# Pool-mixer mask construction spread across the modulation loop, and clearing of the expert accumulator moved into the expert-choice phase

A Trainium2 kernel in raw Bass, reviewed for correctness before it was run.

## The reference

~~~python
import functools
import jax, jax.numpy as jnp
from jax import lax
import numpy as np
D_MODEL = 1024
BATCH = 1
SEQ = 128
DEPTH = 1
DEC_BATCH = 1
DEC_SEQ = 2048
PAST_LEN = 256
GRID_W = 64
NA_HEAD_DIM = 64
NA_WIDTH = D_MODEL // 2
NA_HEADS = NA_WIDTH // NA_HEAD_DIM
NA_KH_MAX = 8
NA_KW = 16
NA_QB = 16
NA_KC = min(GRID_W, NA_QB + NA_KW)
HG_DK = 64
HG_DV = 64
HG_WIDTH = D_MODEL // 4
HG_HEADS = HG_WIDTH // HG_DK
HG_CHUNK = 64
POOL_WINDOWS = (2, 4, 8, 16)
POOL_GROUPS = len(POOL_WINDOWS)
POOL_WIDTH = D_MODEL // 4
POOL_GROUP_DIM = POOL_WIDTH // POOL_GROUPS
MIX_WIDTH = NA_WIDTH + HG_WIDTH + POOL_WIDTH
IN_WIDTH = 3 * NA_WIDTH + 5 * HG_WIDTH + POOL_WIDTH
N_EXPERTS = 16
EXPERT_FF = 1024
EC_CAPACITY_FACTOR = 2
CTX_BLOCK = 128
EPS = 1e-6
NEG_BIG = -1e30
kernel_name = 'hybrid_na_hgrn2_pool_ec_diffusion_step'
def rms_norm(x, g):
    xf = x.astype(jnp.float32)
    y = xf * lax.rsqrt(jnp.mean(jnp.square(xf), axis=-1, keepdims=True) + EPS)
    return (y * g.astype(jnp.float32)).astype(x.dtype)
def _modulation(cond, ada_w_l, ada_b_l):
    m = jax.nn.silu(cond) @ ada_w_l + ada_b_l
    return jnp.split(m[:, None, :], 6, axis=-1)
def _split_proj(p):
    sizes = [NA_WIDTH] * 3 + [HG_WIDTH] * 5 + [POOL_WIDTH]
    return jnp.split(p, np.cumsum(sizes)[:-1].tolist(), axis=-1)
def _dense_ctx_attention(q, k, v):
    B, M, H, hd = q.shape
    nb = M // CTX_BLOCK
    qb = (q * hd ** -0.5).reshape(B, nb, CTX_BLOCK, H, hd).swapaxes(0, 1)
    def blk(qi):
        s = jnp.einsum('bqhd,bmhd->bhqm', qi, k).astype(jnp.float32)
        p = jax.nn.softmax(s, axis=-1).astype(v.dtype)
        return jnp.einsum('bhqm,bmhd->bqhd', p, v)
    o = lax.map(blk, qb)
    return o.swapaxes(0, 1).reshape(B, M, H * hd)
def _na_col_tables():
    nqb = GRID_W // NA_QB
    qc = np.arange(nqb)[:, None] * NA_QB + np.arange(NA_QB)[None]
    kstart = np.clip(np.arange(nqb) * NA_QB - NA_KW // 2, 0, GRID_W - NA_KC)
    kc = kstart[:, None] + np.arange(NA_KC)[None]
    ws = np.clip(qc - NA_KW // 2, 0, GRID_W - NA_KW)
    mask = (kc[:, None, :] >= ws[..., None]) & (kc[:, None, :] < ws[..., None] + NA_KW)
    dc = np.clip(kc[:, None, :] - qc[..., None] + NA_KW - 1, 0, 2 * NA_KW - 2)
    return kc, mask, dc
def _na_latent(q, k, v, ctx_k, ctx_v, rpb):
    B, N, H, hd = q.shape
    rows = N // GRID_W
    kh = min(NA_KH_MAX, rows)
    nqb = GRID_W // NA_QB
    col_idx, mask, dc_idx = _na_col_tables()
    mask = jnp.asarray(mask)[:, :, None, :]
    qg = (q * hd ** -0.5).reshape(B, rows, nqb, NA_QB, H, hd)
    kg = k.reshape(B, rows, GRID_W, H, hd)
    vg = v.reshape(B, rows, GRID_W, H, hd)
    bias_c = rpb[:, :, dc_idx]
    def row_fn(r):
        rs = jnp.clip(r - kh // 2, 0, rows - kh)
        k_rows = lax.dynamic_slice_in_dim(kg, rs, kh, axis=1)[:, :, col_idx]
        v_rows = lax.dynamic_slice_in_dim(vg, rs, kh, axis=1)[:, :, col_idx]
        q_r = lax.dynamic_index_in_dim(qg, r, axis=1, keepdims=False)
        dr_idx = rs + jnp.arange(kh) - r + NA_KH_MAX - 1
        bias = jnp.take(bias_c, dr_idx, axis=1).transpose(0, 2, 3, 1, 4)
        s_loc = jnp.einsum('bjqhd,bijkhd->bhjqik', q_r, k_rows).astype(jnp.float32) + bias
        s_loc = jnp.where(mask, s_loc, NEG_BIG)
        s_ctx = jnp.einsum('bjqhd,bmhd->bhjqm', q_r, ctx_k).astype(jnp.float32)
        n_loc = kh * NA_KC
        s = jnp.concatenate([s_loc.reshape(B, H, nqb, NA_QB, n_loc), s_ctx], axis=-1)
        p = jax.nn.softmax(s, axis=-1).astype(v.dtype)
        p_loc = p[..., :n_loc].reshape(B, H, nqb, NA_QB, kh, NA_KC)
        o = (jnp.einsum('bhjqik,bijkhd->bjqhd', p_loc, v_rows)
             + jnp.einsum('bhjqm,bmhd->bjqhd', p[..., n_loc:], ctx_v))
        return o.reshape(B, GRID_W, H * hd)
    o = lax.map(row_fn, jnp.arange(rows))
    return o.swapaxes(0, 1).reshape(B, N, H * hd)
def _hgrn_gate(f_lin, lb):
    B, N, _ = f_lin.shape
    log_f = jnp.logaddexp(jnp.log(lb), jnp.log1p(-lb) + jax.nn.log_sigmoid(f_lin.astype(jnp.float32)))
    k = -jnp.expm1(log_f)
    return k.reshape(B, N, HG_HEADS, HG_DK), log_f.reshape(B, N, HG_HEADS, HG_DK)
def _hgrn_chunk_scan(q, k, v, log_f, s0):
    B, N, H, DK = q.shape
    DV = v.shape[-1]
    nc = N // HG_CHUNK
    def to_chunks(a):
        return a.reshape(B, nc, HG_CHUNK, H, a.shape[-1]).swapaxes(0, 1)
    causal = jnp.tril(jnp.ones((HG_CHUNK, HG_CHUNK), dtype=bool))[None, :, :, None, None]
    def step(S, inp):
        qc, kc, vc, lf = inp
        b = jnp.cumsum(lf, axis=1)
        diff = b[:, :, None] - b[:, None, :]
        decay = jnp.exp(jnp.where(causal, diff, -jnp.inf))
        a = jnp.einsum('bthk,bshk,btshk->bhts', qc, kc, decay)
        o = (jnp.einsum('bhts,bshv->bthv', a, vc)
             + jnp.einsum('bthk,bhkv->bthv', qc * jnp.exp(b), S))
        b_last = b[:, -1]
        S_new = (jnp.exp(b_last)[..., None] * S
                 + jnp.einsum('bshk,bshv->bhkv', kc * jnp.exp(b_last[:, None] - b), vc))
        return S_new, o
    s_fin, o = lax.scan(step, s0, (to_chunks(q), to_chunks(k), to_chunks(v), to_chunks(log_f)))
    return o.swapaxes(0, 1).reshape(B, N, H, DV), s_fin
def _pool_mixer(a, pool_w_l, pool_scale_l):
    B, N, _ = a.shape
    af = a.astype(jnp.float32).reshape(B, N, POOL_GROUPS, POOL_GROUP_DIM)
    cs = jnp.pad(jnp.cumsum(af, axis=1), ((0, 0), (1, 0), (0, 0), (0, 0)))
    t = jnp.arange(N)
    pooled = []
    for gi, w in enumerate(POOL_WINDOWS):
        lo = jnp.clip(t - w // 2, 0, N)
        hi = jnp.clip(t + w // 2, 0, N)
        win_sum = cs[:, hi, gi] - cs[:, lo, gi]
        pooled.append(win_sum / (hi - lo).astype(jnp.float32)[:, None] - af[:, :, gi])
    p = jnp.stack(pooled, axis=2)
    y = jnp.einsum('bngc,gcd->bngd', p, pool_w_l.astype(jnp.float32)).reshape(B, N, POOL_WIDTH)
    return (y * pool_scale_l.astype(jnp.float32)).astype(a.dtype)
def _token_mixers(u, w_in_l, lb_l, hg_norm_l, pool_w_l, pool_scale_l, attend, s0_f, s0_b):
    B, N, _ = u.shape
    na_q, na_k, na_v, hg_q, hg_ff, hg_fb, hg_i, hg_g, pool_in = _split_proj(u @ w_in_l)
    def heads(a, h):
        return a.reshape(B, N, h, -1)
    k_na = heads(na_k, NA_HEADS)
    v_na = heads(na_v, NA_HEADS)
    o_na = attend(heads(na_q, NA_HEADS), k_na, v_na)
    q = heads(jax.nn.silu(hg_q.astype(jnp.float32)), HG_HEADS)
    v = heads(hg_i.astype(jnp.float32), HG_HEADS)
    k_f, lf_f = _hgrn_gate(hg_ff, lb_l[0])
    k_b, lf_b = _hgrn_gate(hg_fb, lb_l[1])
    o_f, s_f = _hgrn_chunk_scan(q, k_f, v, lf_f, s0_f)
    o_b, s_b = _hgrn_chunk_scan(q[:, ::-1], k_b[:, ::-1], v[:, ::-1], lf_b[:, ::-1], s0_b)
    o_hg = rms_norm(o_f + o_b[:, ::-1], hg_norm_l.reshape(HG_HEADS, HG_DV))
    o_hg = (o_hg * jax.nn.silu(heads(hg_g.astype(jnp.float32), HG_HEADS))).reshape(B, N, HG_WIDTH)
    o_pool = _pool_mixer(pool_in, pool_w_l, pool_scale_l)
    mix = jnp.concatenate([o_na, o_hg.astype(u.dtype), o_pool], axis=-1)
    return mix, k_na, v_na, s_f, s_b
def _expert_choice_ffn(u, w_router_l, w_gate_l, w_up_l, w_down_l):
    B, N, D = u.shape
    cap = EC_CAPACITY_FACTOR * N // N_EXPERTS
    aff = jax.nn.softmax(jnp.einsum('bnd,de->ben', u, w_router_l).astype(jnp.float32), axis=1)
    gate, idx = lax.top_k(aff, cap)
    xs = jax.vmap(lambda ub, ib: ub[ib])(u, idx)
    hid = jax.nn.silu(jnp.einsum('becd,edf->becf', xs, w_gate_l)) * jnp.einsum('becd,edf->becf', xs, w_up_l)
    out = jnp.einsum('becf,efd->becd', hid, w_down_l) * gate[..., None].astype(u.dtype)
    return jax.vmap(lambda ob, ib: jnp.zeros((N, D), ob.dtype).at[ib.reshape(-1)].add(ob.reshape(-1, D)))(out, idx)
def setup_inputs(seed: int = 0) -> dict:
    key = jax.random.key(seed)
    ks = jax.random.split(key, 24)
    D = D_MODEL
    def nrm(k, shape, s=1.0):
        return jax.random.normal(k, shape, jnp.float32) * s
    return {
        'x_prompt': nrm(ks[0], (BATCH, SEQ, D)),
        'x_sample': nrm(ks[1], (DEC_BATCH, DEC_SEQ, D)),
        'cache_na_k': nrm(ks[2], (DEC_BATCH, DEPTH, PAST_LEN, NA_HEADS, NA_HEAD_DIM)),
        'cache_na_v': nrm(ks[3], (DEC_BATCH, DEPTH, PAST_LEN, NA_HEADS, NA_HEAD_DIM)),
        'state_hgrn': nrm(ks[4], (DEC_BATCH, DEPTH, 2, HG_HEADS, HG_DK, HG_DV), 0.5),
        'c': nrm(ks[5], (DEC_BATCH, D)),
        'c_ctx': nrm(ks[6], (D,)),
        'ada_w': nrm(ks[7], (DEPTH, D, 6 * D), 0.5 * D ** -0.5),
        'ada_b': nrm(ks[8], (DEPTH, 6 * D), 0.02),
        'norm_pre_mix': 1.0 + nrm(ks[9], (DEPTH, D), 0.05),
        'norm_post_mix': 1.0 + nrm(ks[10], (DEPTH, D), 0.05),
        'norm_pre_ffn': 1.0 + nrm(ks[11], (DEPTH, D), 0.05),
        'norm_post_ffn': 1.0 + nrm(ks[12], (DEPTH, D), 0.05),
        'w_in': nrm(ks[13], (DEPTH, D, IN_WIDTH), D ** -0.5),
        'w_out': nrm(ks[14], (DEPTH, MIX_WIDTH, D), MIX_WIDTH ** -0.5),
        'na_rpb': nrm(ks[15], (DEPTH, NA_HEADS, 2 * NA_KH_MAX - 1, 2 * NA_KW - 1), 0.5),
        'hg_lb': nrm(ks[16], (DEPTH, 2, HG_WIDTH), 0.5),
        'hg_norm': 1.0 + nrm(ks[17], (DEPTH, HG_WIDTH), 0.05),
        'pool_w': nrm(ks[18], (DEPTH, POOL_GROUPS, POOL_GROUP_DIM, POOL_GROUP_DIM), POOL_GROUP_DIM ** -0.5),
        'pool_scale': 1.0 + nrm(ks[19], (DEPTH, POOL_WIDTH), 0.05),
        'w_router': nrm(ks[20], (DEPTH, D, N_EXPERTS), D ** -0.5),
        'w_gate': nrm(ks[21], (DEPTH, N_EXPERTS, D, EXPERT_FF), D ** -0.5),
        'w_up': nrm(ks[22], (DEPTH, N_EXPERTS, D, EXPERT_FF), D ** -0.5),
        'w_down': nrm(ks[23], (DEPTH, N_EXPERTS, EXPERT_FF, D), EXPERT_FF ** -0.5),
    }
def reference(x_prompt, x_sample, cache_na_k, cache_na_v, state_hgrn, c, c_ctx, ada_w, ada_b,
              norm_pre_mix, norm_post_mix, norm_pre_ffn, norm_post_ffn, w_in, w_out, na_rpb,
              hg_lb, hg_norm, pool_w, pool_scale, w_router, w_gate, w_up, w_down):
    lb_all = jnp.cumsum(jax.nn.softmax(hg_lb.astype(jnp.float32), axis=0), axis=0)
    lb_all = lb_all - lb_all[:1]
    def layer(x, cond, l, attend, s0_f, s0_b):
        sh1, sc1, g1, sh2, sc2, g2 = _modulation(cond, ada_w[l], ada_b[l])
        u = rms_norm(x, norm_pre_mix[l]) * (1 + sc1) + sh1
        mix, k, v, s_f, s_b = _token_mixers(u, w_in[l], lb_all[l], hg_norm[l], pool_w[l], pool_scale[l],
                                            attend, s0_f, s0_b)
        x = x + g1 * rms_norm(mix @ w_out[l], norm_post_mix[l])
        u = rms_norm(x, norm_pre_ffn[l]) * (1 + sc2) + sh2
        ff = _expert_choice_ffn(u, w_router[l], w_gate[l], w_up[l], w_down[l])
        x = x + g2 * rms_norm(ff, norm_post_ffn[l])
        return x, k, v, s_f, s_b
    x = x_prompt
    zero_state = jnp.zeros((x_prompt.shape[0], HG_HEADS, HG_DK, HG_DV), jnp.float32)
    ks, vs, sts = [], [], []
    for l in range(DEPTH):
        x, k, v, s_f, s_b = layer(x, c_ctx[None], l, _dense_ctx_attention, zero_state, zero_state)
        ks.append(k)
        vs.append(v)
        sts.append(jnp.stack([s_f, s_b], axis=1))
    y_prompt = x
    new_cache_na_k = jnp.stack(ks, axis=1)
    new_cache_na_v = jnp.stack(vs, axis=1)
    new_state_hgrn = jnp.stack(sts, axis=1).astype(x_prompt.dtype)
    x = x_sample
    for l in range(DEPTH):
        attend = functools.partial(_na_latent, ctx_k=cache_na_k[:, l], ctx_v=cache_na_v[:, l], rpb=na_rpb[l])
        x, _, _, _, _ = layer(x, c, l, attend,
                              state_hgrn[:, l, 0].astype(jnp.float32), state_hgrn[:, l, 1].astype(jnp.float32))
    y_sample = x
    return (y_prompt, y_sample, new_cache_na_k, new_cache_na_v, new_state_hgrn)
_drawn_inputs = setup_inputs
def setup_inputs(seed=0):
    import zlib
    import numpy as np
    out = dict(_drawn_inputs(seed))
    spreads = {}
    factors = {'state_hgrn': 34.782, 'norm_post_ffn': 4.116, 'hg_norm': 2.873}
    for name, (base, spread) in spreads.items():
        noise = np.random.default_rng([zlib.crc32(name.encode()), seed]).standard_normal(out[name].shape)
        drawn = base * np.exp(spread * noise) if base else spread * noise
        out[name] = __import__('jax').numpy.asarray(drawn.astype(out[name].dtype))
    for name, factor in factors.items():
        out[name] = (out[name] * factor).astype(out[name].dtype)
    return out
~~~

## The kernel before

This version passed the check below.

Parts that the change does not touch are left out, as marked.

~~~python
import numpy as np
import concourse.bass as bass
from concourse import mybir
from contextlib import ExitStack
F32 = mybir.dt.float32
F32R = mybir.dt.float32r
BF16 = mybir.dt.bfloat16
I32 = mybir.dt.int32
ALU = mybir.AluOpType
ACT = mybir.ActivationFunctionType
AX = mybir.AxisListType
P = 128
D = 1024
KD = D // P
N_LAT, N_CTX = 2048, 128
TILES = (N_LAT + N_CTX) // P
LAT_TILES = N_LAT // P
CTX_TILE = LAT_TILES
N_TOK = TILES * P
PAST = 256
HD = 64
NA_W, HG_W, POOL_W = 512, 256, 256
HGP_W = 5 * HG_W + POOL_W
IN_W = 3 * NA_W + HGP_W
EPS = 1e-6
E_N, FF = 16, 1024
CAP_LAT, CAP_CTX = 2 * N_LAT // E_N, 2 * N_CTX // E_N
NEG_BIG = -1e30
LAT, CTX = 0, 1
class Mem:
# ... lines 31 to 40 left out
    def sb(self, name, shape, dt=F32):
        return self.stack.enter_context(self.nc.sbuf_tensor(name, shape, dt))
    def ps(self, name, shape=(P, 512), dt=F32):
        return self.stack.enter_context(self.nc.psum_tensor(name, list(shape), dt))
    def sem(self, name):
        self.sems.append(self.nc.alloc_semaphore(name))
        return self.sems[-1]
def constants(nc, g):
    with Mem(nc) as m:
        s_fill = m.sem("const_fill")
        with nc.Block() as block:
            @block.gpsimd
            def _(pool):
                nc.gpsimd.memset(g.ident[:, :], 0.0).then_inc(s_fill, 1)
                nc.gpsimd.memset(g.ones[:, :], 1.0)
                nc.gpsimd.memset(g.eps[:, :], EPS)
# ... lines 57 to 59 left out
HG_MASKS = 12
POOL_MASKS = 24
MASKS = 2 * HG_MASKS + POOL_MASKS
def hg_masks(masks, rev):
    return masks[:, 0:6, :], masks[:, 6, :], masks[:, 7:12, :]
def fill_hg_masks(nc, masks, rev, link):
# ... lines 66 to 78 left out
    for l in range(5):
        S = P >> l
# ... lines 81 to 108 left out
WINDOWS = (2, 4, 8, 16)
def pool_masks(masks):
    G = len(WINDOWS)
    return (masks[:, 0:4 * G, :].rearrange("p (v w) t -> p v w t", v=4), masks[:, 4 * G:5 * G, :], masks[:, 5 * G:6 * G, :])
def fill_pool_bands(nc, masks, band, ti, link):
    _, prev, nxt = pool_masks(masks)
    def keep_if(ap, base, cm, step):
# ... lines 116 to 121 left out
        else:
            for gi, w in enumerate(WINDOWS):
                link(nc.gpsimd.memset(x[:, gi, :], 1.0 / w))
    for gi, w in enumerate(WINDOWS):
        r = w // 2
        keep_if(band[:, gi, :], r, 1, -1)
        keep_if(band[:, gi, :], r - 1, -1, 1)
        keep_if(prev[:, gi, :], r - P, 1, -1)
        keep_if(nxt[:, gi, :], r - 1 - P, -1, 1)
def fill_pool_cur(nc, g, masks, band, ti, tf, cnt, link):
    cur, _, _ = pool_masks(masks)
    link(nc.vector.tensor_copy(tf[:, :], ti[:, :]))
    for gi, w in enumerate(WINDOWS):
        r = w // 2
        link(nc.vector.tensor_scalar(cnt[:, 1, :], tf[:, :], float(r), float(w), ALU.add, ALU.min))
        link(nc.vector.tensor_scalar(cnt[:, 2, :], tf[:, :], -1.0, float(P + r), ALU.mult, ALU.add))
        link(nc.vector.tensor_scalar(cnt[:, 2, :], cnt[:, 2, :], float(w), None, ALU.min))
        link(nc.vector.scalar_tensor_tensor(out=cnt[:, 3, :], in0=cnt[:, 1, :], scalar=float(-w), in1=cnt[:, 2, :],
                                            op0=ALU.add, op1=ALU.add))
        link(nc.vector.reciprocal(cnt[:, 1:4, :], cnt[:, 1:4, :]))
        link(nc.vector.memset(cnt[:, 0, :], 1.0 / w))
        for v in range(4):
            link(nc.vector.tensor_tensor(cur[:, v, gi, :], band[:, gi, :], cnt[:, v, :], ALU.mult))
            link(nc.vector.tensor_tensor(cur[:, v, gi, :], cur[:, v, gi, :], g.ident[:, :], ALU.subtract))
def modulation(nc, g, a, gates, masks_d):
    CH = 512
    NCH = 6 * D // CH
    RING = 3
    with Mem(nc) as m:
        crow = m.sb("crow", [2 * KD, P])
        csil = m.sb("csil", [2 * KD, P])
        condT = m.sb("condT", [P, 2 * KD])
        nrow = m.sb("nrow", [2 * KD, P])
        normT = m.sb("normT", [P, 2 * KD])
        wada = m.sb("wada", [P, RING, KD, CH])
        brow = m.sb("brow", [1, 6 * D])
        mrow = m.sb("mrow", [2, 6 * D])
        pick = m.sb("pick", [2, 2, P])
        done = m.sb("masks_done", [P, 1])
        masks, band = m.sb("masks", [P, MASKS, P]), m.sb("pool_band", [P, len(WINDOWS), P])
        ti, tf, cnt = m.sb("pool_ti", [P, P], I32), m.sb("pool_tf", [P, P]), m.sb("pool_count", [P, 4, P])
        post = m.sb("post", [1, 2, D])
        gate = m.sb("mod_gate", [1, 2, 2, D])
        cps, nps = m.ps("cps"), m.ps("nps")
        tps = m.ps("tps")
        rps = [m.ps(f"rps{i}") for i in range(2)]
        bps = [m.ps(f"bps{i}") for i in range(2)]
        s_small, s_norm, s_post = m.sem("mod_small"), m.sem("mod_norm"), m.sem("mod_post")
# ... lines 170 to 179 left out
        with nc.Block() as block:
            @block.sync
            def _(sp):
# ... lines 183 to 185 left out
                for c in range(NCH):
                    if c >= RING:
                        sp.wait_ge(s_row, c - RING + 1)
                    sp.dma_start(wada[:, c % RING, :, :], wada_d[:, :, c * CH:(c + 1) * CH]).then_inc(s_w[c % RING], 16)
                    if c == 0:
                        sp.dma_start(nrow[0:KD, :], a["norm_pre_mix"][0].rearrange("(k p) -> k p", p=P)).then_inc(s_norm, 16)
                        sp.dma_start(nrow[KD:2 * KD, :], a["norm_pre_ffn"][0].rearrange("(k p) -> k p", p=P)).then_inc(s_norm, 16)
                        sp.dma_start(post[0:1, 0, :], a["norm_post_mix"]).then_inc(s_post, 16)
                        sp.dma_start(post[0:1, 1, :], a["norm_post_ffn"]).then_inc(s_post, 16)
                sp.wait_ge(s_cur, 1)
                sp.dma_start(masks_d, masks[:, :, :]).then_inc(s_mout, 16)
                sp.wait_ge(s_mout, 16)
                sp.wait_ge(s_gate, 8)
                sp.dma_start(gates.rearrange("(a j) r d -> a j r d", a=1), gate[0:1, :, :, :]).then_inc(s_gout, 16)
                sp.wait_ge(s_gout, 16)
            @block.gpsimd
            def _(pool):
                nc.gpsimd.memset(pick[:, :, :], 1.0).then_inc(s_pick, 1)
                pool.wait_ge(s_pick, 1)
                nc.gpsimd.affine_select(out=pick[:, :, :], in_=pick[:, :, :], compare_op=ALU.is_equal, fill=0.0,
                                        base=0, pattern=[[-1, 2], [0, P]], channel_multiplier=1).then_inc(s_pick, 1)
                n = [0]
                def link(ins):
                    n[0] += 1
                    ins.then_inc(s_pc, 1)
                    pool.wait_ge(s_pc, n[0])
                fill_pool_bands(nc, pom, band, ti, link)
                for rev, x in enumerate(hgm):
                    fill_hg_masks(nc, x, rev, link)
                nc.gpsimd.memset(done[:, :], 0.0).then_inc(s_bands, 1)
            @block.scalar
            def _(act):
                act.wait_ge(s_small, 48)
                nc.scalar.activation(csil[:, :], crow[:, :], ACT.Silu).then_inc(s_silu, 1)
            @block.tensor
            def _(pe):
                pe.wait_ge(s_silu, 1)
                nc.tensor.transpose(cps[:, 0:2 * KD], csil[:, :], g.ident[0:2 * KD, 0:2 * KD]).then_inc(s_ct, 1)
                pe.wait_ge(s_norm, 32)
                nc.tensor.transpose(nps[:, 0:2 * KD], nrow[:, :], g.ident[0:2 * KD, 0:2 * KD]).then_inc(s_ct, 1)
                pe.wait_ge(s_condT, 1)
                for c in range(NCH):
# ... lines 228 to 233 left out
                    nc.tensor.matmul(rps[c % 2][0:2, :], g.ones[0:1, 0:2], brow[0:1, c * CH:(c + 1) * CH],
                                     start=False, stop=True).then_inc(s_row, 1)
                pe.wait_ge(s_rowcp, NCH)
                for j, seg in enumerate(cols_seg):
                    for k in range(KD):
# ... lines 239 to 249 left out
                            nc.tensor.matmul(bps[n % 2][0:1, :], pick[:, r, 0:1], mrow[:, seg * D + h * 512:seg * D + (h + 1) * 512],
                                             start=True, stop=True).then_inc(s_bc, 1)
                            n += 1
            @block.vector
            def _(dve):
                dve.wait_ge(s_ct, 1)
                nc.vector.tensor_copy(condT[:, :], cps[:, 0:2 * KD]).then_inc(s_condT, 1)
                dve.wait_ge(s_ct, 2)
                nc.vector.tensor_copy(normT[:, :], nps[:, 0:2 * KD]).then_inc(s_colcp, 1)
                for c in range(NCH):
                    dve.wait_ge(s_row, c + 1)
                    nc.vector.tensor_copy(mrow[:, c * CH:(c + 1) * CH], rps[c % 2][0:2, :]).then_inc(s_rowcp, 1)
                    if c == NCH - 3:
                        k = [0]
                        def link(ins):
                            k[0] += 1
                            ins.then_inc(s_dc, 1)
                            dve.wait_ge(s_dc, k[0])
                        dve.wait_ge(s_bands, 1)
                        fill_pool_cur(nc, g, pom, band, ti, tf, cnt, link)
                        nc.vector.memset(done[:, :], 0.0).then_inc(s_cur, 1)
                dve.wait_ge(s_cols, 1)
                dve.wait_ge(s_colcp, 1)
                cv = tps[:, 0:8 * KD].rearrange("p (j k r) -> p j r k", j=4, r=2)
                for sub in range(2):
                    for r in range(2):
                        nc.vector.tensor_copy(g.shift[:, sub, r, :], cv[:, 2 * sub, r, :])
                        nc.vector.scalar_tensor_tensor(out=g.scale[:, sub, r, :], in0=cv[:, 2 * sub + 1, r, :], scalar=1.0,
                                                       in1=normT[:, sub * KD:(sub + 1) * KD], op0=ALU.add, op1=ALU.mult)
                dve.wait_ge(s_post, 32)
# ... lines 280 to 289 left out
def norm_transpose(nc, g, a):
    RING, UR = 3, 4
    with Mem(nc) as m:
# ... lines 293 to 303 left out
        with nc.Block() as block:
# ... lines 305 to 351 left out
            def _(dve):
                def low_part(t):
                    dve.wait_ge(s_uh, t + 1)
                    nc.vector.tensor_tensor(g.uL[:, :, t * P:(t + 1) * P], u[:, t % UR], g.uH[:, :, t * P:(t + 1) * P],
                                            ALU.subtract).then_inc(s_ul, 1)
                def evacuate(t):
                    r = LAT if t < LAT_TILES else CTX
# ... lines 359 to 367 left out
                for t in range(TILES):
                    dve.wait_ge(s_root, t + 1)
                    nc.vector.reciprocal(rs[:, t:t + 1], rt[:, t:t + 1]).then_inc(s_rs, 1)
                    dve.wait_ge(s_rs, t + 1)
                    if t >= 2:
                        dve.wait_ge(s_t, 2 * (t - 1))
                    nc.vector.tensor_scalar(xn[:, t % 2, :], xt[:, t % RING, :], rs[:, t:t + 1], None, ALU.mult).then_inc(s_xn, 1)
                    if t >= 1:
                        evacuate(t - 1)
# ... lines 377 to 379 left out
def projections(nc, g, a, out, qk_d, v_d, hgp):
    C = 512
    FIRST_SLOT, N_SLOTS = (0, 3, 6), (3, 3, 2)
    SIG = (slice(0, 512), slice(0, 256), slice(0, 256))
    FIRST_KEY = (2, 1)
    FCOL = (slice(256, 512), slice(0, 256), None)
    QB, KB, VB = range(3)
    LOADS, PLACES, H = 3, 3 * KD // 2, KD // 2
    with Mem(nc) as m:
# ... lines 389 to 403 left out
        N = len(steps)
        first_steps = [(b, f, c) for b in (QB, KB) for f in range(C // P) for c in range((N_TOK + 511) // 512)]
        first_steps += [(KB, None, CTX_TILE)] + [(VB, None, t) for t in range(TILES)]
        M = len(first_steps)
        blocks = [b for b, _, _ in first_steps] + [3 + c for c, _ in steps]
        LAST_OF = [max(i for i, b in enumerate(blocks) if b == x) for x in range(6)]
# ... lines 410 to 567 left out
def hg_pass(nc, g, a, out, hgp, masks_d, rev, o_fwd):
    with Mem(nc) as m:
# ... lines 570 to 573 left out
        T, NS = len(order), 2 * len(order)
        R = 6
# ... lines 576 to 579 left out
        QK = m.sb(f"hg_QK{rev}", [P, 2, 2, 2, P])
        EX = m.sb(f"hg_EX{rev}", [P, 3, 6, P])
        EN = m.sb(f"hg_EN{rev}", [P, 2, P])
        EY = m.sb(f"hg_EY{rev}", [P, 2, HG_W])
        Z = m.sb(f"hg_Z{rev}", [P, 2, 4, P])
        Z8 = m.sb(f"hg_Z8{rev}", [P, 2, 2, P])
        QB = m.sb(f"hg_QB{rev}", [P, 2, P])
        KH = m.sb(f"hg_KH{rev}", [P, 2, HG_W])
        AM = m.sb(f"hg_AM{rev}", [P, 2, 5, P])
        AS = m.sb(f"hg_AS{rev}", [P, 2, 2, P])
        S = [m.sb(f"hg_S{i}{rev}", [P, 2, P]) for i in range(2)]
        RO = 4
        ON = m.sb(f"hg_ON{rev}", [P, RO, HG_W])
        SQ = m.sb(f"hg_SQ{rev}", [P, HG_W])
        SS = m.sb(f"hg_SS{rev}", [P, RO, 4])
# ... lines 595 to 872 left out
def pool_mixer(nc, g, a, hgp, masks_d):
    G = len(WINDOWS)
# ... lines 875 to 949 left out
ROWS_PER_TILE = 2
SLOTS = 14
PAIRS = 4
def bias_scratch(nc, g, a, skew):
    R, W = 8 * 15, 31
# ... lines 955 to 969 left out
def attention(nc, g, a, out, skew, qk_d, v_d):
    with Mem(nc) as m:
        HEADS, N_KEY = 2 * PAIRS, N_TOK + PAST
# ... lines 973 to 975 left out
        KL = m.sb("at_k_low", [HD, 2, N_KEY], F32R)
        V, cv = m.sb("at_V", [P, 2, TILES, P]), m.sb("at_cv", [P, 2, 2, P])
        ck = m.sb("at_ck", [P, 2, 2, HD])
        F = m.sb("at_F", [P, 2, SLOTS, 64])
        BI = m.sb("at_BI", [P, 2, 9 * 64 + PAST])
        cm, cneg = m.sb("at_cm", [P, 64]), m.sb("at_cneg", [P, 64])
        Z = m.sb("at_zero", [P, PAST])
        S = m.sb("at_S", [P, 2, 9 * 64 + PAST])
        PT = m.sb("at_PT", [P, 2, 7, P])
        O = g.mixT[:, 7, :].rearrange("p (t c) -> p t c", c=P)
        mx = m.sb("at_mx", [P, 4, 4])
        ri = m.sb("at_ri", [P, 2])
        SA = [m.ps(f"at_SA{i}") for i in range(2)]
        SB = [m.ps(f"at_SB{i}") for i in range(2)]
        TA, TB, PO, PM = m.ps("at_TA"), m.ps("at_TB"), m.ps("at_PO"), m.ps("at_PM")
# ... lines 991 to 997 left out
        NB = 2 * TILES
        NEXT_AT = 5
# ... lines 1000 to 1246 left out
def output_projection(nc, g, a, gates, x1_d, xn_d):
    with Mem(nc) as m:
# ... lines 1249 to 1260 left out
        Y = [m.ps(f"op_Y{i}", (P, 2, 512)) for i in range(2)]
# ... lines 1262 to 1268 left out
        with nc.Block() as block:
# ... lines 1270 to 1392 left out
            def _(dve):
                def residual(t):
# ... lines 1395 to 1406 left out
                    if t >= 2:
                        dve.wait_ge(s_T, t - 1)
                    nc.vector.tensor_scalar(xn[:, b, :], x1[:, b, :], st[:, b, 1:2], None, ALU.mult).then_inc(s_xn, 1)
                def features(t):
                    dve.wait_ge(s_T, t + 1)
# ... lines 1412 to 1417 left out
                def soft(t):
# ... lines 1419 to 1422 left out
                    dve.wait_ge(s_ri, 2 * t + 1)
                    nc.vector.tensor_scalar(sm[:, 1:2], sm[:, 0:1], -1.0, None, ALU.mult).then_inc(s_mx, 1)
                    dve.wait_ge(s_ex, t + 1)
                    nc.vector.reciprocal(sm[:, 3:4], sm[:, 2:3]).then_inc(s_ri, 1)
                    dve.wait_ge(s_ri, 2 * t + 2)
                    nc.vector.tensor_scalar(g.aff[:, t, :], ev[:, :], sm[:, 3:4], None, ALU.mult).then_inc(s_af, 1)
                def low_parts(t):
                    dve.wait_ge(s_mh2, t + 1)
                    nc.vector.tensor_tensor(mL[:, t % 2], g.mixT[:, :, t * P:(t + 1) * P], mH[:, t % 2], ALU.subtract).then_inc(s_ml, 1)
                for k in range(8):
                    dve.wait_ge(s_wh, k + 1)
                    nc.vector.tensor_tensor(woL[:, k, :], wo[:, k % 2, :], woH[:, k, :], ALU.subtract).then_inc(s_wl, 1)
                    if k < 2:
                        low_parts(k)
                dve.wait_ge(s_g, 16)
                for t in range(TILES + 2):
                    if t < TILES:
                        residual(t)
                    if t + 2 < TILES:
                        low_parts(t + 2)
                    if 1 <= t <= TILES:
                        features(t - 1)
                    if t >= 2:
                        soft(t - 2)
def choose(nc, g):
    LE, ALL = LAT_TILES * E_N, TILES * E_N
    BITS = 30
    NP = 5
    with Mem(nc) as m:
        thr = m.sb("ch_thr", [P, 2 * E_N], I32)
        cand = m.sb("ch_cand", [P, 2 * E_N], I32)
        inc = m.sb("ch_inc", [P, 2 * E_N], I32)
        one, sixteen, before = m.sb("ch_one", [P, P], BF16), m.sb("ch_16", [P, P], BF16), m.sb("ch_before", [P, P], BF16)
        mask, eq, chosen = (m.sb("ch_" + x, [P, TILES, E_N], BF16) for x in ("mask", "eq", "chosen"))
        need = m.sb("ch_need", [P, 2 * E_N])
        t0, place = m.sb("ch_t0", [P, TILES, E_N]), m.sb("ch_place", [P, TILES, E_N])
        slot = m.sb("ch_slot", [P, CAP_LAT])
        OH = m.sb("ch_OH", [P, 2, TILES, CAP_LAT], BF16)
        pay = m.sb("ch_pay", [P, TILES, E_N, NP], BF16)
        lists = m.sb("ch_lists", [P, 3, E_N, NP])
        rowf = m.sb("ch_rowf", [P, 3, E_N])
        pc, pp = m.ps("ch_pc"), m.ps("ch_pp")
        pl = [m.ps(f"ch_pl{i}") for i in range(2)]
        sem = lambda x: m.sem("ch_" + x)
        s_k, s_cst, s_m, s_cnt, s_d, s_pre, s_oh, s_l, s_le = map(sem, ("k", "cst", "m", "cnt", "d", "pre", "oh", "l", "le"))
        with nc.Block() as block:
            @block.gpsimd
            def _(pool):
                nc.gpsimd.memset(one[:, :], 1.0)
                nc.gpsimd.memset(sixteen[:, :], float(CAP_LAT // CAP_CTX))
                nc.gpsimd.memset(before[:, :], 1.0).then_inc(s_k, 1)
                nc.gpsimd.iota(slot[:, :], [[1, CAP_LAT]], base=0, channel_multiplier=0, allow_small_or_imprecise_dtypes=True)
                nc.gpsimd.iota(pay[:, :, :, 0:1], [[0, ALL]], base=0, channel_multiplier=1, allow_small_or_imprecise_dtypes=True)
                nc.gpsimd.iota(pay[:, :, :, 1:2], [[1, TILES], [0, E_N]], base=0, channel_multiplier=0,
                               allow_small_or_imprecise_dtypes=True).then_inc(s_k, 1)
                pool.wait_ge(s_k, 2)
                nc.gpsimd.affine_select(out=before[:, :], in_=before[:, :], compare_op=ALU.is_ge, fill=0.0, base=-1,
                                        pattern=[[1, P]], channel_multiplier=-1).then_inc(s_cst, 1)
# ... lines 1481 to 1510 left out
            def _(dve):
                k = [0]
                def link(ins):
                    k[0] += 1
                    ins.then_inc(s_d, 1)
                    dve.wait_ge(s_d, k[0])
                aff_l, aff_c = g.aff[:, 0:LAT_TILES, :], g.aff[:, CTX_TILE, :]
# ... lines 1518 to 1574 left out
def experts(nc, g, a, xn_d, ff_d):
    CAP = CAP_LAT + CAP_CTX
    FB, DB = FF // P, D // P
    CHUNKS = 6
    CW = 2 * P
    LOADS, SPLITS = 3, 4
    AHEAD = SPLITS - 1
    UNITS = 2 * CHUNKS
    GROUPS = ((0, P), (P, P), (2 * P, CAP_CTX))
    with Mem(nc) as m:
        W = m.sb("ex_w", [P, LOADS, 4 * KD * P])
        WH, WL = m.sb("ex_whigh", [P, SPLITS, 2 * KD * P], F32R), m.sb("ex_wlow", [P, SPLITS, 2 * KD * P], F32R)
        XG, XC = m.sb("ex_XG", [P, 2, D]), m.sb("ex_XC", [CAP_CTX, D])
# ... lines 1588 to 1593 left out
        YR, YC = m.sb("ex_YR", [P, 2, D]), m.sb("ex_YC", [CAP_CTX, D])
        sel_in, sel_out = m.sb("ex_sel_in", [P, 3], I32), m.sb("ex_sel_out", [P, 3], I32)
        G = [m.ps(f"ex_G{i}") for i in range(2)]
        U = [m.ps(f"ex_U{i}") for i in range(2)]
        Y = [m.ps(f"ex_Y{i}") for i in range(2)]
        T = [m.ps(f"ex_T{i}") for i in range(2)]
        sem = lambda x: m.sem("ex_" + x)
        s_w = [sem(f"w{i}") for i in range(LOADS)]
        s_high, s_low, s_xl, s_hv, s_hh = sem("high"), sem("low"), sem("xl"), sem("hv"), sem("hh")
        s_z, s_zo, s_gu, s_sil, s_h, s_tx, s_dn, s_ty = map(sem, ("z", "zo", "gu", "sil", "h", "tx", "dn", "ty"))
        s_xe = [sem("xe0"), sem("xe1")]
        s_ye = [sem("ye0"), sem("ye1")]
        s_re = [sem("re0"), sem("re1")]
        zero = m.sb("ex_zero", [P, D])
        s_si, s_so, s_g, s_sc = sem("si"), sem("so"), sem("g"), sem("sc")
        def over_experts(eng, body):
            body(0, True, False)
            body(1, False, False)
            with eng.Fori(2, E_N - 1) as e:
                body(e, False, False)
            body(E_N - 1, False, True)
        def unit(u):
            w, parts = W[:, u // 2 % LOADS, :], (WH[:, u % SPLITS, :], WL[:, u % SPLITS, :])
# ... lines 1617 to 1621 left out
        with nc.Block() as block:
# ... lines 1623 to 1635 left out
                            else:
                                h = slice(i * FB // 2, (i + 1) * FB // 2)
                                c = (q - CHUNKS + 2) * 2 * CW
                                dst = W[:, q % LOADS, :].rearrange("p (f c) -> p f c", c=2 * CW)[:, h]
                                src = rows_of("w_down")[:, h, c:c + 2 * CW]
                            sp.dma_start(dst, src).then_inc(s_w[q % LOADS], 16)
                over_experts(sp, body)
            @block.gpsimd
            def _(pool):
                nc.gpsimd.memset(zero[:, :], 0.0).then_inc(s_z, 1)
                def gather(e, first):
                    if not first:
                        pool.wait_ge(s_tx, KD * e)
                    nc.gpsimd.tensor_copy(sel_in[:, 0:2], g.rows[:, 0:2, e])
                    nc.gpsimd.tensor_copy(sel_in[0:CAP_CTX, 2:3], g.rows[0:CAP_CTX, 2:3, e]).then_inc(s_si, 1)
                    pool.wait_ge(s_si, e + 1)
                    for i in range(3):
                        n = P if i < 2 else CAP_CTX
                        dst = XG[:, i, :] if i < 2 else XC[:, :]
                        pool.indirect_dma_start(dst, None, xn_d, bass.IndirectOffsetOnAxis(ap=sel_in[0:n, i:i + 1], axis=0)).then_inc(s_g, 16)
                def body(e, first, last):
                    if first:
                        gather(0, True)
                    if not last:
                        gather(e + 1, False)
                    if not first:
                        pool.wait_ge(s_sc, 48 * e)
                    nc.gpsimd.tensor_copy(sel_out[:, 0:2], g.rows[:, 0:2, e])
                    nc.gpsimd.tensor_copy(sel_out[0:CAP_CTX, 2:3], g.rows[0:CAP_CTX, 2:3, e]).then_inc(s_so, 1)
                    pool.wait_ge(s_so, e + 1)
                    if first:
                        pool.wait_ge(s_zo, 16)
                    for b in range(2):
                        pool.wait_ge(s_re[b], 3 * e + 3)
                    for i in range(3):
                        n = P if i < 2 else CAP_CTX
                        src = YR[:, i, :] if i < 2 else YC[:, :]
                        pool.indirect_dma_start(ff_d, bass.IndirectOffsetOnAxis(ap=sel_out[0:n, i:i + 1], axis=0), src, None,
                                                compute_op=ALU.add).then_inc(s_sc, 16)
                for e in range(E_N):
                    body(e, e == 0, e == E_N - 1)
# ... lines 1677 to 1682 left out
            def _(pe):
                def inputs(e, first, blocks=range(KD)):
                    pe.wait_ge(s_g, 48 * e + 48)
                    for k in blocks:
# ... lines 1687 to 1691 left out
                        for i, (c, n) in enumerate(GROUPS):
                            src = XG[:, i, k * P:(k + 1) * P] if i < 2 else XC[:, k * P:(k + 1) * P]
                            last = nc.tensor.transpose(T[b][:, c:c + n], src, g.ident[0:n, 0:n])
                        last.then_inc(s_tx, 1)
                def outputs(e, i, inputs_out):
                    c, n = GROUPS[i]
                    for b in range(2):
# ... lines 1699 to 1703 left out
                        for d in range(4):
                            mm = nc.tensor.transpose(T[b][0:n, d * P:(d + 1) * P], yT[:, 4 * b + d, c:c + n], g.ident[:, :])
                        mm.then_inc(s_ty, 1)
                def body(e, first, last):
                    if first:
                        inputs(0, True)
                    pe.wait_ge(s_xl, (KD // 2) * e + KD // 2)
                    for f in range(FB):
                        pe.wait_ge(s_low, UNITS * e + f + 1)
                        _, high, low = unit(f)
                        if f >= 2 or not first:
                            pe.wait_ge(s_h, FB * e + f - 1)
                        for i, ps in enumerate((G, U)):
                            for k in range(KD):
                                mm = product(ps[f % 2][:, 0:CAP], high[:, i, k, :], low[:, i, k, :], xsH[:, k, :], xsL[:, k, :],
                                             k == 0, k == KD - 1)
                        mm.then_inc(s_gu, 1)
                        if not first and f < 3:
                            outputs(e - 1, f, KD)
                    if not last:
                        inputs(e + 1, first, (0, 1))
                    pe.wait_ge(s_h, FB * e + FB)
                    for d in range(DB):
                        if d % 2 == 0:
# ... lines 1728 to 1734 left out
                        for f in range(FB):
                            mm = product(Y[d % 2][:, 0:CAP], high[:, f, c], low[:, f, c], hsH[:, f, :], hsL[:, f, :],
                                         f == 0, f == FB - 1)
                        mm.then_inc(s_dn, 1)
                        if not last and d < KD // 2 - 1:
                            inputs(e + 1, first, (2 * d + 2, 2 * d + 3))
# ... lines 1741 to 1749 left out
            def _(act):
                def inputs(e, first, blocks=range(KD)):
                    for k in (k for k in blocks if k % 2 == 0):
                        act.wait_ge(s_tx, KD * e + k + 1)
                        if k == 0 and not first:
                            act.wait_ge(s_gu, FB * e)
                        if k >= 4 or not first:
                            act.wait_ge(s_xl, (KD // 2) * e + k // 2 - 1)
# ... lines 1758 to 1762 left out
                def outputs(e, i):
                    act.wait_ge(s_ty, 6 * e + 2 * i + 1)
                    if i == 0 and not (isinstance(e, int) and e == 0):
                        act.wait_ge(s_sc, 48 * e)
                    dst, src, gate = rows(e, i, 0)
                    nc.scalar.activation(dst, src, ACT.Copy, scale=gate).then_inc(s_re[0], 1)
                def high(e, u, first, last):
# ... lines 1770 to 1775 left out
                    if u >= SPLITS:
                        act.wait_ge(s_gu, FB * e + u - SPLITS + 1)
                    elif not first:
                        act.wait_ge(s_dn, DB * e - DB + 2 * u + 2)
                    v, h, _ = unit(u)
                    nc.scalar.activation(h, v, ACT.Copy).then_inc(s_high, 1)
                def body(e, first, last):
# ... lines 1783 to 1786 left out
                    for f in range(FB):
                        high(e, f + AHEAD, first, last)
                        act.wait_ge(s_gu, FB * e + f + 1)
                        if f >= 2 or not first:
                            act.wait_ge(s_h, FB * e + f - 1)
                        nc.scalar.activation(sil[:, f % 2, :], G[f % 2][:, 0:CAP], ACT.Silu).then_inc(s_sil, 1)
                        if not first and f < 3:
                            outputs(e - 1, f)
                    if not last:
                        inputs(e + 1, False, (0, 1))
                    for d in range(0, DB, 2):
                        high(e, FB + AHEAD + d // 2, first, last)
                        act.wait_ge(s_dn, DB * e + d + 1)
                        if d == 0 and not first:
                            act.wait_ge(s_ty, 6 * e)
                        nc.scalar.activation(yT[:, d, :], Y[0][:, 0:CAP], ACT.Copy).then_inc(s_ye[0], 1)
                        if not last and d < KD // 2 - 1:
                            inputs(e + 1, False, range(2 * d + 2, min(2 * d + 6, KD)))
                    if last:
                        for i in range(3):
                            outputs(e, i)
                act.wait_ge(s_z, 1)
                act.dma_start(ff_d.rearrange("(t p) d -> p t d", p=P), zero[:, :].unsqueeze(1).to_broadcast([P, TILES, D])).then_inc(s_zo, 16)
                over_experts(act, body)
            @block.vector
            def _(dve):
                def inputs(e, first, blocks=range(KD)):
                    for k in (k for k in blocks if k % 2 == 1):
                        dve.wait_ge(s_tx, KD * e + k + 1)
                        if k == 1 and not first:
                            dve.wait_ge(s_gu, FB * e)
                        for dst in (xs[:, k % 4], xsH[:, k]):
                            for r, (c, n) in ((LAT, (0, 2 * P)), (CTX, GROUPS[2])):
# ... lines 1820 to 1824 left out
                        nc.vector.tensor_tensor(xsL[:, k - 1:k + 1, :], xs[:, k % 4 - 1:k % 4 + 1, :], xsH[:, k - 1:k + 1, :],
                                                ALU.subtract).then_inc(s_xl, 1)
                def outputs(e, i):
                    dve.wait_ge(s_ty, 6 * e + 2 * i + 2)
                    if i == 0 and not (isinstance(e, int) and e == 0):
                        dve.wait_ge(s_sc, 48 * e)
                    dst, src, gate = rows(e, i, 1)
                    nc.vector.tensor_scalar(dst, src, gate, None, ALU.mult).then_inc(s_re[1], 1)
                def low(e, u, last):
                    if u >= UNITS and last:
                        return
                    dve.wait_ge(s_high, UNITS * e + u + 1)
                    v, h, l = unit(u % UNITS)
                    nc.vector.tensor_tensor(l, v, h, ALU.subtract).then_inc(s_low, 1)
                def body(e, first, last):
                    if first:
# ... lines 1841 to 1843 left out
                    for f in range(FB):
                        low(e, f + AHEAD, last)
                        dve.wait_ge(s_sil, FB * e + f + 1)
                        if f == 0 and not first:
                            dve.wait_ge(s_dn, DB * e)
                        nc.vector.tensor_tensor(hs[:, f % 2, :], sil[:, f % 2, :], U[f % 2][:, 0:CAP], ALU.mult).then_inc(s_hv, 1)
                        dve.wait_ge(s_hv, FB * e + f + 1)
                        nc.vector.tensor_copy(hsH[:, f, :], hs[:, f % 2, :]).then_inc(s_hh, 1)
                        dve.wait_ge(s_hh, FB * e + f + 1)
                        nc.vector.tensor_tensor(hsL[:, f, :], hs[:, f % 2, :], hsH[:, f, :], ALU.subtract).then_inc(s_h, 1)
                        if not first and f < 3:
                            outputs(e - 1, f)
                    if not last:
                        inputs(e + 1, False, (0, 1))
                    for d in range(DB):
                        if d % 2 == 0:
                            low(e, FB + AHEAD + d // 2, last)
                        else:
                            dve.wait_ge(s_dn, DB * e + d + 1)
                            if d == 1 and not first:
                                dve.wait_ge(s_ty, 6 * e)
                            nc.vector.tensor_copy(yT[:, d, :], Y[1][:, 0:CAP]).then_inc(s_ye[1], 1)
                        if not last and d < KD // 2 - 1:
# ... lines 1867 to 1871 left out
def finish(nc, g, gates, x1_d, ff_d, out):
    R = 4
    with Mem(nc) as m:
# ... lines 1875 to 1884 left out
        with nc.Block() as block:
            @block.sync
            def _(sp):
                sp.dma_start(G2[:, :, :], gates[1].partition_broadcast(P)).then_inc(s_g, 16)
                for t in range(TILES):
                    if t >= R:
                        sp.wait_ge(s_y, t - R + 1)
                    sp.dma_start(ff[:, t % R, :], ff_d[t * P:(t + 1) * P, :]).then_inc(s_in[t % R], 16)
                    sp.dma_start(x1[:, t % R, :], x1_d[t * P:(t + 1) * P, :]).then_inc(s_in[t % R], 16)
            @block.gpsimd
# ... lines 1895 to 1930 left out
def program(nc, a, out):
    dram = lambda name, shape: nc.dram_tensor(name, shape, F32, kind="Internal").ap()
# ... lines 1933 to 1941 left out
    with Mem(nc) as m:
# ... lines 1943 to 1958 left out
            g.mixT = mm.sb("mixT", [P, 8, N_TOK])
            bias_scratch(nc, g, a, skew)
            attention(nc, g, a, out, skew, qk_d, v_d)
            with Mem(nc) as mo:
                o_fwd = mo.sb("o_fwd", [P, TILES, HG_W])
                hg_pass(nc, g, a, out, hgp, masks_d, 0, o_fwd)
                hg_pass(nc, g, a, out, hgp, masks_d, 1, o_fwd)
            pool_mixer(nc, g, a, hgp, masks_d)
            output_projection(nc, g, a, gates, x1_d, xn_d)
        choose(nc, g)
        experts(nc, g, a, xn_d, ff_d)
        finish(nc, g, gates, x1_d, ff_d, out)
_INS = ['x_prompt', 'x_sample', 'cache_na_k', 'cache_na_v', 'state_hgrn', 'c', 'c_ctx', 'ada_w', 'ada_b',
        'norm_pre_mix', 'norm_post_mix', 'norm_pre_ffn', 'norm_post_ffn', 'w_in', 'w_out', 'na_rpb',
        'hg_lb', 'hg_norm', 'pool_w', 'pool_scale', 'w_router', 'w_gate', 'w_up', 'w_down']
_OUTS = [('y_prompt', (1, N_CTX, D)), ('y_sample', (1, N_LAT, D)), ('nk', (1, 1, N_CTX, 8, HD)),
         ('nv', (1, 1, N_CTX, 8, HD)), ('ns', (1, 1, 2, 4, HD, HD))]
def kernel(**inputs):
    import numpy as _np
# ... lines 1978 to 1982 left out
    for name in _INS:
        x = _np.ascontiguousarray(inputs[name])
        arrays[f"in_{name}"] = x
        a[name] = nc.dram_tensor(f"in_{name}", x.shape, _mybir.dt.from_np(x.dtype), kind="ExternalInput").ap()
    for name, shape in _OUTS:
        out[name] = nc.dram_tensor(f"out_{name}", shape, _mybir.dt.float32, kind="ExternalOutput").ap()
# ... lines 1989 to 1992 left out
~~~

## The change

The change takes two pieces of set-up work off the critical path. In `modulation`, GpSimd signals once when the pool bands are ready and again when the HGRN masks are ready, so VectorE can build the pool masks one window per column chunk while GpSimd is still filling HGRN masks. In `choose`, GpSimd zeroes a tile and the sync queue broadcasts it over `ff_d` while the top-k search runs. `experts` can then start without its own zero tile, zeroing DMA or wait.

~~~diff
--- before.py
+++ after.py
@@ -127,26 +127,28 @@
         keep_if(band[:, gi, :], r, 1, -1)
         keep_if(band[:, gi, :], r - 1, -1, 1)
         keep_if(prev[:, gi, :], r - P, 1, -1)
         keep_if(nxt[:, gi, :], r - 1 - P, -1, 1)
-def fill_pool_cur(nc, g, masks, band, ti, tf, cnt, link):
+def fill_pool_cur(nc, g, masks, band, ti, tf, cnt, gi, link):
     cur, _, _ = pool_masks(masks)
-    link(nc.vector.tensor_copy(tf[:, :], ti[:, :]))
-    for gi, w in enumerate(WINDOWS):
-        r = w // 2
-        link(nc.vector.tensor_scalar(cnt[:, 1, :], tf[:, :], float(r), float(w), ALU.add, ALU.min))
-        link(nc.vector.tensor_scalar(cnt[:, 2, :], tf[:, :], -1.0, float(P + r), ALU.mult, ALU.add))
-        link(nc.vector.tensor_scalar(cnt[:, 2, :], cnt[:, 2, :], float(w), None, ALU.min))
-        link(nc.vector.scalar_tensor_tensor(out=cnt[:, 3, :], in0=cnt[:, 1, :], scalar=float(-w), in1=cnt[:, 2, :],
-                                            op0=ALU.add, op1=ALU.add))
-        link(nc.vector.reciprocal(cnt[:, 1:4, :], cnt[:, 1:4, :]))
-        link(nc.vector.memset(cnt[:, 0, :], 1.0 / w))
-        for v in range(4):
-            link(nc.vector.tensor_tensor(cur[:, v, gi, :], band[:, gi, :], cnt[:, v, :], ALU.mult))
-            link(nc.vector.tensor_tensor(cur[:, v, gi, :], cur[:, v, gi, :], g.ident[:, :], ALU.subtract))
+    if gi == 0:
+        link(nc.vector.tensor_copy(tf[:, :], ti[:, :]))
+    w = WINDOWS[gi]
+    r = w // 2
+    link(nc.vector.tensor_scalar(cnt[:, 1, :], tf[:, :], float(r), float(w), ALU.add, ALU.min))
+    link(nc.vector.tensor_scalar(cnt[:, 2, :], tf[:, :], -1.0, float(P + r), ALU.mult, ALU.add))
+    link(nc.vector.tensor_scalar(cnt[:, 2, :], cnt[:, 2, :], float(w), None, ALU.min))
+    link(nc.vector.scalar_tensor_tensor(out=cnt[:, 3, :], in0=cnt[:, 1, :], scalar=float(-w), in1=cnt[:, 2, :],
+                                        op0=ALU.add, op1=ALU.add))
+    link(nc.vector.reciprocal(cnt[:, 1:4, :], cnt[:, 1:4, :]))
+    link(nc.vector.memset(cnt[:, 0, :], 1.0 / w))
+    for v in range(4):
+        link(nc.vector.tensor_tensor(cur[:, v, gi, :], band[:, gi, :], cnt[:, v, :], ALU.mult))
+        link(nc.vector.tensor_tensor(cur[:, v, gi, :], cur[:, v, gi, :], g.ident[:, :], ALU.subtract))
 def modulation(nc, g, a, gates, masks_d):
     CH = 512
     NCH = 6 * D // CH
+    FIRST_WINDOW = 5
     RING = 3
     with Mem(nc) as m:
         crow = m.sb("crow", [2 * KD, P])
         csil = m.sb("csil", [2 * KD, P])
@@ -156,9 +158,9 @@
         wada = m.sb("wada", [P, RING, KD, CH])
         brow = m.sb("brow", [1, 6 * D])
         mrow = m.sb("mrow", [2, 6 * D])
         pick = m.sb("pick", [2, 2, P])
-        done = m.sb("masks_done", [P, 1])
+        done, made = m.sb("cur_done", [P, 1]), m.sb("masks_done", [P, 2])
         masks, band = m.sb("masks", [P, MASKS, P]), m.sb("pool_band", [P, len(WINDOWS), P])
         ti, tf, cnt = m.sb("pool_ti", [P, P], I32), m.sb("pool_tf", [P, P]), m.sb("pool_count", [P, 4, P])
         post = m.sb("post", [1, 2, D])
         gate = m.sb("mod_gate", [1, 2, 2, D])
@@ -191,8 +193,9 @@
                         sp.dma_start(nrow[0:KD, :], a["norm_pre_mix"][0].rearrange("(k p) -> k p", p=P)).then_inc(s_norm, 16)
                         sp.dma_start(nrow[KD:2 * KD, :], a["norm_pre_ffn"][0].rearrange("(k p) -> k p", p=P)).then_inc(s_norm, 16)
                         sp.dma_start(post[0:1, 0, :], a["norm_post_mix"]).then_inc(s_post, 16)
                         sp.dma_start(post[0:1, 1, :], a["norm_post_ffn"]).then_inc(s_post, 16)
+                sp.wait_ge(s_bands, 2)
                 sp.wait_ge(s_cur, 1)
                 sp.dma_start(masks_d, masks[:, :, :]).then_inc(s_mout, 16)
                 sp.wait_ge(s_mout, 16)
                 sp.wait_ge(s_gate, 8)
@@ -209,11 +212,12 @@
                     n[0] += 1
                     ins.then_inc(s_pc, 1)
                     pool.wait_ge(s_pc, n[0])
                 fill_pool_bands(nc, pom, band, ti, link)
+                nc.gpsimd.memset(made[:, 0:1], 0.0).then_inc(s_bands, 1)
                 for rev, x in enumerate(hgm):
                     fill_hg_masks(nc, x, rev, link)
-                nc.gpsimd.memset(done[:, :], 0.0).then_inc(s_bands, 1)
+                nc.gpsimd.memset(made[:, 1:2], 0.0).then_inc(s_bands, 1)
             @block.scalar
             def _(act):
                 act.wait_ge(s_small, 48)
                 nc.scalar.activation(csil[:, :], crow[:, :], ACT.Silu).then_inc(s_silu, 1)
@@ -255,20 +259,21 @@
                 dve.wait_ge(s_ct, 1)
                 nc.vector.tensor_copy(condT[:, :], cps[:, 0:2 * KD]).then_inc(s_condT, 1)
                 dve.wait_ge(s_ct, 2)
                 nc.vector.tensor_copy(normT[:, :], nps[:, 0:2 * KD]).then_inc(s_colcp, 1)
+                k = [0]
+                def link(ins):
+                    k[0] += 1
+                    ins.then_inc(s_dc, 1)
+                    dve.wait_ge(s_dc, k[0])
                 for c in range(NCH):
                     dve.wait_ge(s_row, c + 1)
                     nc.vector.tensor_copy(mrow[:, c * CH:(c + 1) * CH], rps[c % 2][0:2, :]).then_inc(s_rowcp, 1)
-                    if c == NCH - 3:
-                        k = [0]
-                        def link(ins):
-                            k[0] += 1
-                            ins.then_inc(s_dc, 1)
-                            dve.wait_ge(s_dc, k[0])
-                        dve.wait_ge(s_bands, 1)
-                        fill_pool_cur(nc, g, pom, band, ti, tf, cnt, link)
-                        nc.vector.memset(done[:, :], 0.0).then_inc(s_cur, 1)
+                    if 0 <= c - FIRST_WINDOW < len(WINDOWS):
+                        if c == FIRST_WINDOW:
+                            dve.wait_ge(s_bands, 1)
+                        fill_pool_cur(nc, g, pom, band, ti, tf, cnt, c - FIRST_WINDOW, link)
+                nc.vector.memset(done[:, :], 0.0).then_inc(s_cur, 1)
                 dve.wait_ge(s_cols, 1)
                 dve.wait_ge(s_colcp, 1)
                 cv = tps[:, 0:8 * KD].rearrange("p (j k r) -> p j r k", j=4, r=2)
                 for sub in range(2):
@@ -1443,9 +1448,9 @@
                     if 1 <= t <= TILES:
                         features(t - 1)
                     if t >= 2:
                         soft(t - 2)
-def choose(nc, g):
+def choose(nc, g, ff_d):
     LE, ALL = LAT_TILES * E_N, TILES * E_N
     BITS = 30
     NP = 5
     with Mem(nc) as m:
@@ -1464,11 +1469,19 @@
         pc, pp = m.ps("ch_pc"), m.ps("ch_pp")
         pl = [m.ps(f"ch_pl{i}") for i in range(2)]
         sem = lambda x: m.sem("ch_" + x)
         s_k, s_cst, s_m, s_cnt, s_d, s_pre, s_oh, s_l, s_le = map(sem, ("k", "cst", "m", "cnt", "d", "pre", "oh", "l", "le"))
+        zero = m.sb("ch_zero", [P, D])
+        s_z, s_zo = sem("z"), sem("zo")
         with nc.Block() as block:
+            @block.sync
+            def _(sp):
+                sp.wait_ge(s_z, 1)
+                sp.dma_start(ff_d.rearrange("(t p) d -> p t d", p=P), zero[:, :].unsqueeze(1).to_broadcast([P, TILES, D])).then_inc(s_zo, 16)
+                sp.wait_ge(s_zo, 16)
             @block.gpsimd
             def _(pool):
+                nc.gpsimd.memset(zero[:, :], 0.0).then_inc(s_z, 1)
                 nc.gpsimd.memset(one[:, :], 1.0)
                 nc.gpsimd.memset(sixteen[:, :], float(CAP_LAT // CAP_CTX))
                 nc.gpsimd.memset(before[:, :], 1.0).then_inc(s_k, 1)
                 nc.gpsimd.iota(slot[:, :], [[1, CAP_LAT]], base=0, channel_multiplier=0, allow_small_or_imprecise_dtypes=True)
@@ -1599,13 +1612,12 @@
         T = [m.ps(f"ex_T{i}") for i in range(2)]
         sem = lambda x: m.sem("ex_" + x)
         s_w = [sem(f"w{i}") for i in range(LOADS)]
         s_high, s_low, s_xl, s_hv, s_hh = sem("high"), sem("low"), sem("xl"), sem("hv"), sem("hh")
-        s_z, s_zo, s_gu, s_sil, s_h, s_tx, s_dn, s_ty = map(sem, ("z", "zo", "gu", "sil", "h", "tx", "dn", "ty"))
+        s_gu, s_sil, s_h, s_tx, s_dn, s_ty = map(sem, ("gu", "sil", "h", "tx", "dn", "ty"))
         s_xe = [sem("xe0"), sem("xe1")]
         s_ye = [sem("ye0"), sem("ye1")]
         s_re = [sem("re0"), sem("re1")]
-        zero = m.sb("ex_zero", [P, D])
         s_si, s_so, s_g, s_sc = sem("si"), sem("so"), sem("g"), sem("sc")
         def over_experts(eng, body):
             body(0, True, False)
             body(1, False, False)
@@ -1641,9 +1653,8 @@
                             sp.dma_start(dst, src).then_inc(s_w[q % LOADS], 16)
                 over_experts(sp, body)
             @block.gpsimd
             def _(pool):
-                nc.gpsimd.memset(zero[:, :], 0.0).then_inc(s_z, 1)
                 def gather(e, first):
                     if not first:
                         pool.wait_ge(s_tx, KD * e)
                     nc.gpsimd.tensor_copy(sel_in[:, 0:2], g.rows[:, 0:2, e])
@@ -1662,10 +1673,8 @@
                         pool.wait_ge(s_sc, 48 * e)
                     nc.gpsimd.tensor_copy(sel_out[:, 0:2], g.rows[:, 0:2, e])
                     nc.gpsimd.tensor_copy(sel_out[0:CAP_CTX, 2:3], g.rows[0:CAP_CTX, 2:3, e]).then_inc(s_so, 1)
                     pool.wait_ge(s_so, e + 1)
-                    if first:
-                        pool.wait_ge(s_zo, 16)
                     for b in range(2):
                         pool.wait_ge(s_re[b], 3 * e + 3)
                     for i in range(3):
                         n = P if i < 2 else CAP_CTX
@@ -1804,10 +1813,8 @@
                             inputs(e + 1, False, range(2 * d + 2, min(2 * d + 6, KD)))
                     if last:
                         for i in range(3):
                             outputs(e, i)
-                act.wait_ge(s_z, 1)
-                act.dma_start(ff_d.rearrange("(t p) d -> p t d", p=P), zero[:, :].unsqueeze(1).to_broadcast([P, TILES, D])).then_inc(s_zo, 16)
                 over_experts(act, body)
             @block.vector
             def _(dve):
                 def inputs(e, first, blocks=range(KD)):
@@ -1964,9 +1971,9 @@
                 hg_pass(nc, g, a, out, hgp, masks_d, 0, o_fwd)
                 hg_pass(nc, g, a, out, hgp, masks_d, 1, o_fwd)
             pool_mixer(nc, g, a, hgp, masks_d)
             output_projection(nc, g, a, gates, x1_d, xn_d)
-        choose(nc, g)
+        choose(nc, g, ff_d)
         experts(nc, g, a, xn_d, ff_d)
         finish(nc, g, gates, x1_d, ff_d, out)
 _INS = ['x_prompt', 'x_sample', 'cache_na_k', 'cache_na_v', 'state_hgrn', 'c', 'c_ctx', 'ada_w', 'ada_b',
         'norm_pre_mix', 'norm_post_mix', 'norm_pre_ffn', 'norm_post_ffn', 'w_in', 'w_out', 'na_rpb',
~~~

## The check

The check is the build for the chip, then a run in the instruction-level simulator with its race detector on. The run must end, and the outputs must be finite and agree with the reference within bounds. The ways it can end:

A. it passes
B. a data race: two accesses to the same memory (SBUF, PSUM or DRAM) that nothing orders, a PSUM bank conflict among them
C. a semaphore race: a wait that different increments can meet, or an increment or clear that is not ordered with a wait and can change what the wait sees
D. deadlock or hang: instructions wait on each other for ever, whether the build finds the cycle, the simulator stops, or the run times out
E. NaN or inf turns up in an output or on the way
F. wrong values: finite, but they differ from the reference by more than the check allows
G. a read of memory that was never written or still holds another tile's data, or an access out of bounds
H. the build refuses the kernel: no space, an operand or instruction that the hardware rules do not allow, or a check of the builder such as low-precision accumulation
I. the chip stops the program with an error

## The review, before the run

**Bands and pool masks.** GpSimd runs `fill_pool_bands(nc, pom, band, ti, link)`. Every operation in it goes through `link`, which waits on `s_pc`, so all of them are complete before `memset(made[:, 0:1], 0.0).then_inc(s_bands, 1)`. VectorE waits `s_bands >= 1` at `c == FIRST_WINDOW` and then reads `band` and `ti`. The only later GpSimd work is `fill_hg_masks(nc, x, rev, link)` and the second `memset` of `made`, which take neither of those tensors.

The new overlap is GpSimd writing `hgm` while VectorE writes the `cur` part of `pom`. This place deserves the least trust, because the slices are defined in lines not shown. The sizes give 2 × 12 HGRN masks and 24 pool masks, 48 in all, which is exactly `MASKS`. In the old order the HGRN fill followed the band fill, so overlapping slices would have destroyed `prev`/`nxt` or been overwritten by `cur`. The earlier version passed, so the slices are disjoint.

**Flag tiles.** The old code wrote `done` from both engines, in order. With two signals that could have become an unordered double write. The change avoids it: VectorE alone writes `done`, and GpSimd writes separate columns of `made`.

**Counts on `s_bands`.** There are two increments, both from GpSimd in program order, with many waited operations between them. The first must therefore meet VectorE's wait for 1. Sync waits for 2 and also for `s_cur >= 1` before `dma_start(masks_d, masks[:, :, :])`. That covers all GpSimd and VectorE mask writes.

**Window loop.** `NCH` is 6·1024/512 = 12, so the windows run at c = 5, 6, 7, 8 and all four are built. `tf` is copied only at `gi == 0` and persists. `cnt` is reused for each window, and each read is finished before the next write because `link` waits. `link` and its counter are now created once before the loop, so `s_dc` rises monotonically to 1 + 4·14 = 57. Creating them per window would have restarted the counter and made the waits vacuous.

**Deadlock.** VectorE's wait at c = 5 depends only on GpSimd. GpSimd waits only on its own `s_pick` and `s_pc` in the code shown. PE may stall on `s_rowcp` and sync on `s_row`, but neither feeds back into GpSimd.

**Clearing `ff_d`.** GpSimd zeroes `ch_zero` and increments `s_z`. Sync waits for it, issues the same broadcast DMA that ScalarE issued before, and then executes `sp.wait_ge(s_zo, 16)` inside the block. The Trainium skill's DMA page says only the full 16 means that all data has landed. The write is thus finished before the block ends and before `choose` frees its tile. The first scatter-add is in the next block, so dropping `pool.wait_ge(s_zo, 16)` is safe. It rests on the same phase boundary that already orders `g.rows` between these functions.

**Leftovers in `experts`.** The memset, the wait, the DMA and the `s_z`/`s_zo` names are all removed together. ScalarE needed `s_z` only for its DMA. Its weight and activation work has its own semaphores.

**Space.** `ch_zero` adds 4 KiB per partition to roughly 27 KiB of `choose` tiles, and `mixT` has been released by then. `experts` shrinks by 4 KiB. `made` adds a few bytes. PSUM use is unchanged. `choose` has two more semaphores and `experts` two fewer.

**Address reuse.** `ch_zero` may land where `output_projection` had buffers. Its stores to `x1_d` and `xn_d` must already be complete at the phase boundary for `experts` and `finish` to read them, so nothing should still be in flight.

**Arguments and numerics.** The `fill_pool_cur` call matches its new signature, and `choose(nc, g, ff_d)` receives a name already in scope in `program`. The arithmetic and its order within each window are identical, and `ff_d` still starts at zero.

Chances: A 94%, B 2%, C 1%, D 1%, E 0.3%, F 0.7%, G 0.3%, H 0.5%, I 0.2%.

Forecast: A

## The result

The version passed the check.

## Which parts matter

Each of these was run through the same check:

- the change without its part at lines 160 to 215 (from `done = m.sb("masks_done", [P, 1])`) of the kernel before: passed the check

## Why

The version passed the check with its race detector on. The explanation below is read from the code. One run with a part left out is shown, and it settles only one point.

**Two signals on `s_bands`.** GpSimd raises it once after `fill_pool_bands`, through `nc.gpsimd.memset(made[:, 0:1], 0.0).then_inc(s_bands, 1)`. It raises it again after both calls of `fill_hg_masks`. Both fills are handed `link`, which waits on `s_pc` after each operation given to it; most of their bodies are in lines left out. The value 1 therefore means that `band` and `ti` are finished, and the value 2 means that the HGRN masks are finished too.

VectorE needs only the first and waits for 1 at `c == FIRST_WINDOW`. The mask store needs everything. The value `s_cur` reaches after the last window says nothing of the HGRN masks, because VectorE no longer waits for them. That gap is closed by `sp.wait_ge(s_bands, 2)`. Without that line alone, the store of `masks` could read HGRN masks that GpSimd was still writing (not run).

**The run without lines 160 to 215.** It restores the single `s_bands` increment after the HGRN fill, the single `done` tile and the single wait on `s_cur`, and it keeps the windows spread over c = 5 to 8. It passed. In that form VectorE's wait for 1 covers all GpSimd work, and GpSimd's write of `done` precedes VectorE's. The split signal is therefore not needed for right values. It serves only the overlap. The run does not test any piece of the split by itself, since the extra wait was removed together with the early signal that makes it necessary.

**The flag tiles.** VectorE alone writes `done`, and GpSimd writes the two columns of `made`. Had the second GpSimd signal kept writing `done`, nothing would have ordered it with VectorE's write (not run).

**The spread windows.** NCH is 12, so c = 5, 6, 7 and 8 build all four windows. Each makes 14 linked operations, plus one `tensor_copy` at `gi == 0`, so `s_dc` ends at 57. The counter `k` is created once, before the chunk loop. A fresh counter for each window would have asked for values already reached, and the chain through `cnt` would have lost its order (not run).

**Disjoint masks.** GpSimd now writes HGRN masks while VectorE writes `cur`. The counts 2·12 + 24 equal `MASKS`, and the earlier version passed with the HGRN fill between the bands and `cur`. An overlap there would have spoilt one of them. The slices themselves are in lines left out.

**Clearing `ff_d`.** Sync waits for `s_z`, sends the broadcast store, and then executes `sp.wait_ge(s_zo, 16)` inside the block of `choose`. The zeros have landed before that block ends, so the scatter-adds of `experts` start on cleared rows without a wait of their own. Without the last wait, nothing in view would have waited on `s_zo` for the store (not run).

**What stays open.** How one block is ordered after another is not shown. The kernel already relies on it for `g.rows` and `xn_d`. No time was measured, so the evidence does not say whether the change saves any.

## On a chip

The pass says nothing of speed: the Trainium skill's SBUF page states that a VectorE instruction with two SBUF inputs and a GpSimd instruction that reads SBUF block one another, and the new overlap puts VectorE's `tensor_tensor` mask work beside GpSimd's fills, so the gain may be smaller than planned. For correctness, nothing shown points to a difference on the chip; no run on one is shown.

## The review in hindsight

The forecast was right. The deciding step was to ask what each value of `s_bands` now proves, and to see that sync waits for both signals: "Sync waits for 2 and also for `s_cur >= 1`". The move of the clearing store was closed the same way, by quoting the wait inside the block instead of trusting that the phase would last long enough.

The review also worked out the link count, 1 + 4·14 = 57, and said why the counter had to be created before the loop. That closed one possible slip in splitting the helper.

The disjointness of the HGRN and pool slices was inferred from the earlier pass and the sizes. The inference holds, because the old order put the HGRN fill between the bands and `cur`, and the review said openly that the defining lines were not in view.

The run with lines 160 to 215 left out agrees with the review's reading of the flags: the old single signal is still a sound order, only a later one.

## What to carry to other kernels

When one completion signal is split into an early and a late one, list every consumer of the old signal, including those that relied on it through a third engine, and check which value each now needs. When a helper with a running semaphore count is cut into pieces, check that the count is created once and carries on. When the clearing of a buffer moves to an earlier phase, look for a wait on its full DMA count before that phase ends; the Trainium skill's DMA page says only the full 16 means that all data has landed.
